# A change to a kernel

A Trainium2 kernel in raw Bass. Each change is traced through the code before it is run; then its result is given, and at the end why.

## The inputs

From the reference program:

~~~python
D_MODEL = 1024
BATCH = 1
SEQ = 512
DEPTH = 1
CHUNK = 64
N_META = 16
Q_BLOCK = 128
N_PAD = Q_BLOCK - N_META
PREFIX = N_PAD + N_META
MIX_WIDTH = D_MODEL
RET_HEADS = 4
RET_DV = (MIX_WIDTH // 2) // RET_HEADS
RET_DK = RET_DV // 2
FOX_HEADS = 8
FOX_DH = (MIX_WIDTH // 2) // FOX_HEADS
D_FF = 2816
CONV_W = 3
ROPE_BASE = 10000.0
EPS = 1e-6
NEG = -1e30
RET_QK = RET_HEADS * RET_DK
RET_V = RET_HEADS * RET_DV
FOX_W = FOX_HEADS * FOX_DH
SPLIT_POINTS = (RET_QK, 2 * RET_QK, 2 * RET_QK + RET_V, 2 * RET_QK + 2 * RET_V,
                2 * RET_QK + 2 * RET_V + FOX_W, 2 * RET_QK + 2 * RET_V + 2 * FOX_W,
                2 * RET_QK + 2 * RET_V + 3 * FOX_W)
IN_WIDTH = 2 * RET_QK + 2 * RET_V + 3 * FOX_W + FOX_HEADS
GRID_W = 64
CTX_LEN = 256
N_HEADS = 16
Q_RANK = 256
KV_RANK = 128
NOPE_DIM = 64
ROPE_DIM = 32
V_DIM = 64
ROPE_THETA = 10000.0
ATTN_SCALE = (NOPE_DIM + ROPE_DIM) ** -0.5
CONV_CH = D_MODEL
CONV_WIDTH = 31
CONV_HALF = CONV_WIDTH // 2
def setup_inputs(seed=0):
    out = dict(first_inputs(seed))
    for name, value in second_inputs(seed + 1).items():
        if name != "x":
            out[name + "_2"] = value
    return out
def setup_inputs(seed=0):
    import zlib
    import numpy as np
    out = dict(_drawn_inputs(seed))
    spreads = {}
    factors = {'ret_norm_g': 3.005,
     'conv_b': 2.776,
     'ctx_2': 3.897,
     'norm1_g_2': 6.185,
     'q_norm_g_2': 8.0,
     'kv_norm_g_2': 8.0,
     'conv_b_2': 42.561,
     'conv_ln_g_2': 27.794,
     'conv_ln_b_2': 51.421,
     'final_g_2': 8.187,
     'norm2_g_2': 4.949}
    for name, (base, spread) in spreads.items():
        noise = np.random.default_rng([zlib.crc32(name.encode()), seed]).standard_normal(out[name].shape)
        drawn = base * np.exp(spread * noise) if base else spread * noise
        out[name] = __import__('jax').numpy.asarray(drawn.astype(out[name].dtype))
    for name, factor in factors.items():
        out[name] = (out[name] * factor).astype(out[name].dtype)
    return out
~~~

## The kernel

This version passes the check below. Parts that the changes do not touch are left out, as marked.

~~~python
from collections import namedtuple
from contextlib import ExitStack
from itertools import chain as chained
import numpy as np
import concourse.bass as bass
from concourse import mybir
from concourse.alu_op_type import AluOpType as ALU
ACT = mybir.ActivationFunctionType
F32 = mybir.dt.float32
BF16 = mybir.dt.bfloat16
U32 = mybir.dt.uint32
AX_X = mybir.AxisListType.X
AX_XY = mybir.AxisListType.XY
P = 128
SEQ, D = 512, 1024
KC = D // P
NT = SEQ // P
META, PREFIX = 16, 128
NK = META + SEQ
HALF = NK // 2
EPS = 1e-6
NEG = -1e30
RH, RDK, RDV, CHUNK = 4, 64, 128, 64
FH, FDH = 8, 64
F = 2816
NF = F // P
CTX = 256
NKV = SEQ + CTX
KH = NKV // 2
KT = NKV // P
AH, NOPE, ROPE, VD = 16, 64, 32, 64
QK = NOPE + ROPE
TAPS = 31
EDGE = TAPS // 2
LEAD = 2
NA = LEAD + SEQ
NAH = NA // 2
PH, TOPK, NKEY = 8, 16, 128
NEXP = NKEY * NKEY
# ... lines 40 to 46 stand in the diff
               dw_w=TAPS * KC, dw_b=KC, ln_g=KC, ln_b=KC, cond=2 * KC, b_mod=6 * KC)
def column_places():
    at, places = 0, {}
    for name, n in COLUMNS.items():
        places[name] = (at, at + n)
        at += n
    return places, at
class Tally:
    def __init__(self, sem):
        self.sem, self.n = sem, 0
    def up(self):
        self.n += 1
        return self.sem
    def now(self):
        return self.sem, self.n
class Use:
    def __init__(self, at, pair, filled, out, before, reads, empty):
        self.at, self.pair, self.filled, self.out, self.empty = at, pair, filled, out, empty
        self.before, self.free = before, (out, before + reads)
        self.full = []
    def fill(self):
        sem = self.filled.up()
        self.full.append(self.filled.now())
        return sem
    def after(self, n):
        return self.out, self.before + n
class Psum:
    def __init__(self, tensor, filled, out):
        self.tensor, self.filled, self.out = tensor, filled, out
        self.count, self.at, self.held, self.of, self.emptied = [0] * 8, 0, set(), {}, [None] * 8
        self.own = {}
    def bank(self, n, among):
        if among:
            at = self.own.get(among, 0)
            at += at % n
            self.own[among] = at + n
            return 2 * among[at // 2 % len(among)] + at % 2
        while self.at % n or (self.at % 8) // 2 in self.held:
            self.at += 1
        self.at += n
        return (self.at - n) % 8
    def use(self, key, reads=1, n=1, among=None):
        b = self.bank(n, among)
        empty = [e for e in dict.fromkeys(self.emptied[b:b + n]) if e]
        u = Use(b // 2, self.tensor[:, b:b + n, :], self.filled[b], self.out[b], self.count[b], reads, empty)
        self.count[b] += reads
        self.emptied[b:b + n] = [u.free] * n
        self.of[key] = u
        return u
class Ring:
    def __init__(self, n):
        self.order, self.at, self.loads, self.before, self.turns = list(range(n)), 0, [0] * n, [None] * n, []
    def turn(self, load=True):
        b = self.order[self.at % len(self.order)]
        self.at += 1
        self.loads[b] += load
        self.turns.append((b, self.loads[b], self.before[b]))
        self.before[b] = len(self.turns) - 1
        return self.before[b]
def halves(ap):
    return ap.rearrange("p (a n) -> p a n", a=2)
def tiles():
    return [(NT, META, 0)] + [(j, P, META + j * P) for j in range(NT)]
def flat(ap):
    return ap.rearrange("p h k -> p (h k)")
class Kernel:
    def mod_unit(self, m):
        return 8 + 2 * m
    def weight(self, unit):
        return self.wring[self.ring.turns[unit][0]]
    def arrived(self, unit):
        b, loads, before = self.ring.turns[unit]
        return self.sem.ld_weights[b], 16 * loads
    def picks(self, b):
        return self.order[b][2] * TOPK
    def picks_before(self, b):
        return sum(self.picks(n) for n in range(b))
    def groups(self, b):
        n = self.picks(b)
# ... lines 126 to 132 stand in the diff
        for b, (i, h0, nh) in enumerate(self.order):
            for j0, size in self.groups(b):
                for _ in range(size):
                    pick = len(self.taken)
                    if self.by_pool(pick):
                        on_pool += 1
                        self.taken.append((self.sem.pooled, on_pool))
                    else:
                        on_tensor += 1
                        self.by_tensor.append(pick)
                        self.taken.append((self.sem.picked, on_tensor))
            if h0 + nh == PH:
                on_tensor += i < 2
                self.tile_done.append((self.sem.picked, on_tensor))
    def all_taken(self, n):
        return [max(t for t in self.taken[:n] if t[0] is sem) for sem in (self.sem.picked, self.sem.pooled) if any(t[0] is sem for t in self.taken[:n])]
    def steps(self, b):
        return 2 if self.picks(b) < 4 * TOPK or b == 4 else 1
# ... lines 151 to 168 stand in the diff
        return self.qT[r // 8][:, (r % 8) * 2 * P:(r % 8 + 1) * 2 * P]
Work = namedtuple("Work", "cq ckv rope Q turn V probs probsT")
def memory(k):
    nc = k.nc
    base = -(-nc.sbuf_base // 64) * 64
    def at(name, word, shape, dt=F32):
        return nc.alloc_sbuf_tensor_at(name, shape, dt, offset=base + 4 * word)
    k.ident = at("ident", 0, [P, P])
    k.ident16 = at("ident16", 128, [P, P], BF16)
    k.ones = at("ones", 192, [P, P])
    k.eps = at("eps", 320, [P, 1])
    k.places, n_columns = column_places()
    k.cols = at("cols", 328, [P, n_columns])
    k.x = at("x", 784, [P, NT, D])
    k.spare_row = at("spare_row", 4880, [P, D])
    k.stat = at("stat", 5904, [P, 3, 8])
    k.wring = [at(f"weights{i}", 5928 + UNIT * i, [P, UNIT]) for i in range(3)]
    k.xm = k.spare_row[0:META, :]
    k.mixedT = at("mixedT", 18216, [P, KC, NK])
    k.xnT = at("xnT", 22440, [P, KC, NK])
    k.rv = at("rv", 26664, [P, NT + 1, RH * RDV])
    k.fv = at("fv", 29224, [P, NT + 1, FH * FDH])
    k.rqk = at("rqk", 31784, [P, 4, NK])
    k.fqk = at("fqk", 33896, [P, 8, NK])
    k.silu_rg = at("silu_rg", 38120, [P, RH, NK])
    k.xn1 = at("xn1", 40232, [P, NT, D])
    k.xnm1 = at("xnm1", 44328, [META, D])
    k.scratch1 = at("scratch1", 45352, [P, D])
    k.raw = [at(f"raw{i}", 40232 + NK * i, [P, NK]) for i in range(2)]
    k.turned = [at(f"turned{i}", 41288 + NK * i, [P, NK]) for i in range(2)]
    k.wide = [at(f"wide{i}", 42344 + NK * i, [P, NK]) for i in range(2)]
    scoresT0 = at("scoresT0", 43400, [P, NT + 1, NK])
    k.scoresT = [scoresT0[:], k.xnT[:, 0:NT + 1, :]]
    k.swap1 = at("swap1", 46376, [P, P])
    k.wff = at("wff", 46504, [P, KC, FH])
    k.fb = at("fb", 46568, [FH, 1])
    k.sel = at("sel", 46576, [FH, FH, P])
    k.diag = at("diag", 47600, [P, RH, P])
    k.causal = at("causal", 48112, [P, P])
# ... lines 208 to 262 left out
    BH = PH // 2
# ... lines 264 to 266 left out
    k.subkeys = at("subkeys", 25384, [P, 2 * PH, NKEY])
# ... lines 268 to 271 left out
    k.top = at("top", 52264, [P, 2 * BH, TOPK])
    k.topi = at("topi", 52392, [P, 2 * BH, TOPK], U32)
    k.topf = at("topf", 52520, [P, 2 * BH, TOPK])
    k.best = at("best", 52648, [P, BH, TOPK])
    k.besti = at("besti", 52712, [P, BH, TOPK], U32)
    k.part = at("part", 52776, [P, 2, BH, TOPK], U32)
    k.partf = at("partf", 52904, [P, 2, BH, TOPK])
    k.picked = at("picked", 53032, [P, 2, BH, TOPK])
    k.gsum = at("gsum", 53160, [P, 2, BH])
    k.count16 = at("count16", 53168, [P, TOPK])
    picks = BH * TOPK
    small = [328 + picks * i for i in range(7)] + [128]
    k.expert = [at(f"expert{i}", small[i], [P, picks], U32) for i in range(2)]
    k.gate = [at(f"gate{i}", small[2 + i], [P, BH, TOPK]) for i in range(2)]
# ... lines 286 to 291 left out
def tensor_program(k):
# ... lines 293 to 304 left out
        unit = k.ring.turn()
# ... lines 306 to 332 left out
    def in_projection():
        for key, dst in (("rv", k.rv), ("fv", k.fv)):
# ... lines 335 to 341 left out
            k.ring_done[unit] = u.full[-1]
        pe.wait_ge(s.ld_mixer, 64)
        project("forget", k.wff, 0, k.xnT, FH)
        unit, w = weights(KC, 512)
        for j in range(4):
            u = project(("rqk", j), w, j * P, k.xnT)
            k.ring_done[unit] = u.full[-1]
# ... lines 349 to 353 left out
        unit, w = weights(KC, 512)
        for j in range(RH):
            u = project(("rg", j), w, j * P, k.xnT)
        k.ring_done[unit] = u.full[-1]
        for half in range(2):
# ... lines 359 to 361 left out
            k.ring_done[unit] = u.full[-1]
    def retention():
        def scores(h):
            rows = slice((h % 2) * RDK, (h % 2) * RDK + RDK)
# ... lines 366 to 403 left out
    def fox():
# ... lines 405 to 409 left out
        def scores(c):
# ... lines 411 to 416 left out
            rows = [slice(0, FDH), slice(FDH, P)]
# ... lines 418 to 444 left out
        def values(p):
# ... lines 446 to 448 left out
            for j, n, at in tiles()[1:] + tiles()[:1]:
                for h in (2 * p, 2 * p + 1):
                    rows = slice((h % 2) * FDH, (h % 2) * FDH + FDH)
# ... lines 452 to 456 left out
            for h in (2 * p, 2 * p + 1):
                rows = slice((h % 2) * FDH, (h % 2) * FDH + FDH)
# ... lines 459 to 477 left out
    def out_projection():
# ... lines 479 to 481 left out
        for half in range(2):
# ... lines 483 to 486 left out
            k.ring_done[unit] = u.full[-1]
# ... lines 488 to 495 left out
    def ffn_up():
# ... lines 497 to 502 left out
        for u_ in range(NF // 2):
# ... lines 504 to 516 left out
            k.ring_done[unit] = u.full[-1]
            k.ring.turn()
            mod_finish(u_)
    def ffn_down():
        splits = [(0, 8), (8, 16), (16, NF)]
        for half in range(2):
# ... lines 523 to 525 left out
            for n, (f0, f1) in enumerate(splits):
# ... lines 527 to 539 left out
                k.ring_done[unit] = u.full[-1] if n == len(splits) - 1 else None
                if n < len(splits) - 1:
                    last.then_inc(s.down_read)
                    k.ring_done[unit] = (s.down_read, 2 * half + n + 1)
# ... lines 544 to 550 left out
    def conv_in():
        for i in range(NT):
            pe.wait_ge(*ps.of["hT", i].free)
        for u_ in range(4):
# ... lines 555 to 561 left out
            k.ring_done[unit] = u.full[-1]
        for u_ in range(3):
            gates(u_)
    def gates(u_):
        unit, w = weights(KC, 512)
# ... lines 567 to 569 left out
        k.ring_done[unit] = u.full[-1]
    def latents_and_norm():
        unit, w = weights(KC, 416)
# ... lines 573 to 592 left out
        k.ring_done[unit] = u.full[-1]
# ... lines 594 to 599 left out
    def conv_out():
        for u_ in range(2):
# ... lines 602 to 609 left out
            k.ring_done[unit] = u.full[-1]
# ... lines 611 to 619 left out
    def attention(g):
# ... lines 621 to 630 left out
        def queries(q, parts):
# ... lines 632 to 635 left out
            if q == AH // 4 - 1 and v == 3:
                k.ring_done[unit_q] = u.full[-1]
# ... lines 638 to 642 left out
        def value_rows(p):
# ... lines 644 to 648 left out
            if p == AH // 2 - 1:
                k.ring_done[unit_kv] = u.full[-1]
# ... lines 651 to 663 left out
            last.then_inc(u.fill())
        def transposes(c):
            L = my.probs[c % len(my.probs)]
            u = take(("a_t", g, c), n=2, among=for_turned)
            pe.wait_ge(s.a_p, 32 * g + c + 1)
            for j in range(KT):
                last = pe.transpose(u.pair[:, j // 3, (j % 3) * P:(j % 3 + 1) * P], L[:, j * P:(j + 1) * P], ident[:])
            last.then_inc(u.fill())
        def values(p):
            V, PT = my.V[p % len(my.V)], my.probsT[p % len(my.probsT)]
            u = take(("a_v", g, p), among=for_rest)
            pe.wait_ge(*ps.of["v", g, p].free)
            for c in range(4 * p, 4 * p + 4):
                pe.wait_ge(*ps.of["a_t", g, c].free)
            for j in range(KT):
                for a in range(2):
                    last = pe.matmul(u.pair[a * VD:(a + 1) * VD, 0, 0:PAIR], V[:, j, a * VD:(a + 1) * VD], PT[:, j, a * PAIR:(a + 1) * PAIR],
                                     start=j == 0, stop=j == KT - 1)
            last.then_inc(u.fill())
            return u
        queries(0, range(4))
        yield
        keys(0)
        yield
        yield from k.gap(2)
        for c in range(len(items) + 4):
            if g and 0 <= c - 3 < len(items):
                transposes(c - 3)
            if c < len(items):
                h, i = items[c]
                scores(c)
                if c % 4 == 1 and h + 2 < AH:
                    keys(h // 2 + 1)
                if c % 4 == 2 and h // 4 + 1 < AH // 4:
                    queries(h // 4 + 1, (0, 1) if c % 8 == 2 else (2, 3))
            if g == 0 and 0 <= c - 3 < len(items):
                transposes(c - 3)
            if c >= 4 and c % 4 == 0:
                value_rows(c // 4 - 1)
# ... lines 703 to 713 stand in the diff
                n = 4 * u_ + v
                u = take(("o", g, n))
                for c in range(KC):
# ... lines 717 to 726 stand in the diff
            unit, w = weights(KC, 512)
            if half == 0:
                pe.wait_ge(s.merged, KC * (g + 1))
            for i in tiles_:
                u = take(("out2", half, i))
                for c in range(KC):
# ... lines 733 to 743 stand in the diff
            unit, w = weights(KC, 512)
            for v in range(4):
                u = take(("pq", g, 4 * u_ + v))
# ... lines 747 to 757 stand in the diff
        yield from k.gap(2)
        yield from out2(g, tiles_)
        yield from k.gap(4)
        for i in tiles_:
            pe.wait_ge(s.h2, i + 1)
            turn(("h2T", i), k.h2[:, i, :])
            yield "turn"
        yield from k.gap(2)
        yield from queries2(g, tiles_)
    def mod_row(i):
        u = take(("row", i), n=2)
        pe.wait_ge(s.spread, i + 1)
        for a in range(2):
            last = pe.matmul(u.pair[:, a, :], k.ones[:], k.spare_row[:, a * 512:(a + 1) * 512], start=True, stop=True)
        last.then_inc(u.fill())
    def first_tile():
# ... lines 774 to 786 stand in the diff
        if b == 0:
            pe.wait_ge(s.ld_sub, 16)
        for u_ in range(nh // 2):
            u = take(("route", b, u_), among=(1,) if 0 < b < 4 else None)
            for r in range(2 * h0 + 4 * u_, 2 * h0 + 4 * u_ + 4):
                pe.wait_ge(*ps.of["pq", i // 2, r].free)
                last = pe.matmul(u.pair[:, 0, (r % 4) * P:(r % 4 + 1) * P], k.q(r, i), k.subkeys[:, r, :], start=True, stop=True)
            last.then_inc(u.fill())
    def peer():
        late = chained(attention(1), dense(1))
        pick = n = 0
        for b, (i, h0, nh) in enumerate(k.order):
            last_batch = h0 + nh == PH
            if h0 == 0:
                acc = take(("peer", i), n=2, among=(i % 2,))
                ps.held.add(acc.at)
            for g, (j0, size) in enumerate(k.groups(b)):
                for j in range(j0, j0 + size):
                    slot, loads, before = k.gathers[pick]
                    if not k.by_pool(pick):
                        pe.wait_ge(s.diag, n + 1)
                        pe.wait_ge(s.ld_slot[slot], 16 * loads)
                        for half in range(2):
                            last = pe.matmul(acc.pair[:, half, :], k.diags[n % 8], k.slots[slot][:, D + half * 512:D + (half + 1) * 512],
                                             start=h0 == 0 and j == 0, stop=i > 1 and last_batch and j == nh * TOPK - 1)
                        last.then_inc(s.picked)
                        n += 1
                    pick += 1
                if g == k.route_begins(b) and b + 1 < len(k.order):
                    route(b + 1)
                next(late, None)
            if last_batch and i < 2:
                pe.wait_ge(*max(t for t in k.taken[:pick] if t[0] is s.pooled))
                for half in range(2):
                    last = pe.matmul(acc.pair[:, half, :], ident[:], k.sums[i][:, half * 512:(half + 1) * 512], start=False, stop=True)
                last.then_inc(s.picked)
            if last_batch:
                ps.held.discard(acc.at)
    norm1()
# ... lines 826 to 838 left out
def scalar_program(k):
# ... lines 840 to 1061 left out
    def attention(g):
# ... lines 1063 to 1080 left out
            if g == 0 and p == 1:
                act.wait_ge(s.hold_merged, 16)
            act.activation(halves(K[0:NOPE, 0, :]), u.pair[0:NOPE, :, 0:KH], ACT.Copy)
            act.activation(halves(K[0:NOPE, 1, :]), u.pair[NOPE:P, :, 0:KH], ACT.Copy).then_inc(u.out)
        def value_rows(p):
            n = len(my.V)
            if p >= n:
                act.wait_ge(*of["a_v", g, p - n].full[-1])
            copy_out(("v", g, p), my.V[p % n].rearrange("p (a j) n -> p a (j n)", a=2), of["v", g, p].pair[:, :, 0:KH])
        scale2 = QK ** -0.5
        def exps(c):
            n = len(my.probs)
            L, st = my.probs[c % n], k.mstat[:, c % 4, :]
            if c >= n:
                act.wait_ge(*of["a_t", g, c - n].full[-1])
            act.wait_ge(s.a_nm, 32 * g + c + 1)
            copy_out(("a_s", g, c), halves(L), of["a_s", g, c].pair[:, :, 0:KH], ACT.Exp, bias=st[:, 1:2], scale=scale2, accum_out=st[:, 2:3])
        def transposes(c):
            h, i = items[c]
            n = len(my.probsT)
            if c >= 4 * n and c % 4 == 0:
                act.wait_ge(*of["a_v", g, c // 4 - n].full[-1])
            at = h % 2 * PAIR + i % 2 * P
            copy_out(("a_t", g, c), my.probsT[c // 4 % n][:, :, at:at + P].rearrange("p (a j) t -> p a j t", a=2),
                     of["a_t", g, c].pair[:, :, 0:KH].rearrange("p a (j t) -> p a j t", t=P))
        queries(0)
        yield
        keys(0)
        yield
        yield from k.gap(2)
        for c in range(len(items) + 4):
            if c < len(items):
                h, i = items[c]
                exps(c)
                if c % 4 == 1 and h + 2 < AH:
                    keys(h // 2 + 1)
                if c % 8 == 2 and h // 4 + 1 < AH // 4:
                    queries(h // 4 + 1)
            if 0 <= c - 3 < len(items):
                transposes(c - 3)
# ... lines 1121 to 1126 stand in the diff
    def rows():
        act.wait_ge(*of["a_v", 0, AH // 2 - 1].full[-1])
        load(k.final[:], "norm2_g", s.ld_norm2)
        load(k.subkeys[:], "sub_keys", s.ld_sub)
        load(k.count16[:], "count16", s.ld_count)
        for i in range(NT):
            copy_out(("row", i), halves(k.mod_rows[i]), of["row", i].pair)
            if i == 1:
                hold("rows", of["row", i].free, s.hold_rows)
        act.wait_ge(s.hold_merged, 16)
        act.dma_start(k.work[1].rope, A["rope2"][:, :, PAIR:SEQ]).then_inc(s.ld_rope2, 16)
# ... lines 1138 to 1145 stand in the diff
                rstd(("norm4", tiles_[n]), k.x[:, tiles_[n], :], P, tiles_[n], k.h2[:, tiles_[n], :])
            yield
        for i in tiles_:
            turn(("h2T", i), k.grouped[:, g, :, (i % 2) * P:(i % 2 + 1) * P], [k.ones[:, 0:1]] * KC)
# ... lines 1150 to 1156 stand in the diff
        i, h0, nh = k.order[b]
        if b:
            act.wait_ge(s.gated, b)
        for u_ in range(nh // 2):
            copy_out(("route", b, u_), k.scores[:, 4 * u_:4 * u_ + 4, :].rearrange("p r k -> p (r k)"), of["route", b, u_].pair[:, 0, :])
        for _ in range(12 + (k.steps(b - 1) if b else 0)):
            yield
        g = flat(k.gate[b % 2][:, 0:nh, :])
        act.wait_ge(s.gate_logits, b + 1)
        act.activation(g, g, ACT.Exp).then_inc(s.gate_exp)
        yield
    def finish_tile(i):
        yield
        yield
        act.wait_ge(s.x5, i + 1)
        rstd(("last", i), k.x[:, i, :], P, i, k.h2[:, i, :])
        yield
    def first_tile():
        rows()
# ... lines 1176 to 1182 stand in the diff
            pass
    def peer():
        late = k.lagging(chained(attention(1), dense(1)))
        pick = group = n = 0
        for b, (i, h0, nh) in enumerate(k.order):
            beside = k.beside(b, 2, finish_tile, route)
            cf, hid = k.coef[b % 2], k.hidden[b % 2]
            for j0, size in k.groups(b):
                group += 1
                act.wait_ge(s.hidden, group)
                act.activation(cf[:, j0:j0 + size], hid[:, j0:j0 + size], ACT.Gelu).then_inc(s.gelu)
                act.wait_ge(s.coef, group)
                for j in range(j0, j0 + size):
                    if not k.by_pool(pick):
                        if n > 7:
                            act.wait_ge(*k.taken[k.by_tensor[n - 8]])
                        act.activation(k.diags[n % 8], k.ident[:], ACT.Copy, scale=cf[:, j:j + 1]).then_inc(s.diag)
                        n += 1
                    else:
                        slot, loads, before = k.gathers[pick]
                        row = k.slots[slot][:, D:2 * D]
                        act.wait_ge(s.ld_slot[slot], 16 * loads)
                        act.activation(row, row, ACT.Copy, scale=cf[:, j:j + 1]).then_inc(s.scaled)
                    pick += 1
                for _ in range(k.steps(b)):
                    next(beside, None)
                next(late, None)
            for _ in beside:
                pass
        for _ in finish_tile(NT - 1):
            pass
    loads()
    norm1()
    in_projection()
    retention()
    fox()
    ffn_up()
    ffn_down()
    conv_in()
    latents_and_norm()
# ... lines 1223 to 1227 left out
def vector_program(k):
# ... lines 1229 to 1235 left out
    def turn(key, dst, scale, shift=None):
        u = of[key]
        dve.wait_ge(*u.full[0])
        for c in range(4):
            part = u.pair[:, 0, c * P:(c + 1) * P]
            if shift:
                ins = dve.tensor_scalar(dst[:, c, :], part, scale[c], shift[c], ALU.mult, ALU.add)
            else:
                ins = dve.tensor_scalar(dst[:, c, :], part, scale[c], None, ALU.mult)
# ... lines 1245 to 1358 left out
    def out_projection():
        for half in range(2):
            cut = slice(half * 512, (half + 1) * 512)
            for i, n, at in tiles():
                u = of["out", half, i]
                dst = k.xm[:, cut] if i == NT else k.x[:, i, cut]
                dve.wait_ge(*u.full[-1])
                dve.tensor_tensor(dst, dst, u.pair[0:n, 0, :], ALU.add).then_inc(u.out)
    def mod_sums(m):
        unit = k.mod_unit(m)
# ... lines 1369 to 1380 left out
        k.ring_done[unit] = (s.mod_sum, q + 1)
# ... lines 1382 to 1415 left out
    def ffn_down():
# ... lines 1417 to 1428 left out
        for half in range(2):
            cut = slice(half * 512, (half + 1) * 512)
            for i in range(NT):
                u = of["down", half, i // 2]
                dve.wait_ge(*u.full[i % 2])
                dve.tensor_tensor(k.x[:, i, cut], k.x[:, i, cut], u.pair[:, i % 2, :], ALU.add).then_inc(u.out)
# ... lines 1435 to 1444 left out
    def conv_in():
        def convolve(channels):
            step = {}
            for n in channels:
                dve.wait_ge(*of["glu_y", n].free)
            for j in range(TAPS):
                for n in channels:
# ... lines 1452 to 1454 left out
                    else:
                        dve.wait_ge(*step[n])
                        ins = dve.scalar_tensor_tensor(acc, src, col(k, "dw_w", j * KC + n), acc, ALU.mult, ALU.add)
                        ins.then_inc(v.up() if j < TAPS - 1 else s.conv)
                    step[n] = v.now()
# ... lines 1460 to 1487 left out
    def query_norm():
# ... lines 1489 to 1493 left out
        for x in range(2):
            for g in range(2):
                cut = slice(g * PAIR, (g + 1) * PAIR)
                ins = dve.scalar_tensor_tensor(k.work[g].cq[:, x, :], k.cq[:, x, cut], col(k, "q_g", x), root[:, cut], ALU.mult, ALU.mult)
# ... lines 1498 to 1515 left out
    def attention(g):
        my, items = k.work[g], k.heads_order[g]
        scale2 = QK ** -0.5
        if g:
            dve.wait_ge(*of["pq", 0, 2 * PH - 1].full[-1])
            dve.wait_ge(s.hold_rows, 16)
            dve.wait_ge(s.hold_sig, 16)
            dve.wait_ge(s.ld_rope2, 48)
        def queries(q):
            same, cross = my.turn
            for part, n in ((same, 0), (cross, 1)):
                u = of["q", g, q, 2 + n]
                dve.wait_ge(*u.full[-1])
                dve.tensor_tensor(part, u.pair[:, 0, 0:PAIR], my.rope[:, n, :], ALU.mult).then_inc(u.out)
                dve.wait_ge(*u.free)
            for j in range(4):
                ins = dve.tensor_tensor(my.Q[(4 * q + j) % 8][R, :], same[j * ROPE:(j + 1) * ROPE, :], cross[j * ROPE:(j + 1) * ROPE, :], ALU.add)
            ins.then_inc(s.q_rope)
        def maxima(c):
            u, st = of["a_s", g, c], k.mstat[:, c % 4, :]
            dve.wait_ge(*u.full[-1])
            dve.tensor_reduce(st[:, 0:1], u.pair[:, :, 0:KH], AX_XY, ALU.max).then_inc(v.up())
            dve.wait_ge(*v.now())
            dve.tensor_scalar(st[:, 1:2], st[:, 0:1], -scale2, None, ALU.mult).then_inc(s.a_nm)
        def weights(c):
            L, st = my.probs[c % len(my.probs)], k.mstat[:, c % 4, :]
            dve.wait_ge(*of["a_s", g, c].free)
            dve.reciprocal(st[:, 3:4], st[:, 2:3]).then_inc(v.up())
            dve.wait_ge(*v.now())
            dve.tensor_scalar(L, L, st[:, 3:4], None, ALU.mult).then_inc(s.a_p)
        def values(p):
            u = of["a_v", g, p]
            dve.wait_ge(*u.full[-1])
            dve.tensor_copy(k.heads[:, 2 * g:2 * g + 2, p, :], u.pair[:, 0, 0:PAIR].rearrange("p (i n) -> p i n", i=2)).then_inc(u.out)
        queries(0)
        yield
        yield from k.gap(3)
        for c in range(len(items) + 4):
            if c < len(items):
                h, i = items[c]
                maxima(c)
                if c % 8 == 6 and h // 4 + 1 < AH // 4:
                    queries(h // 4 + 1)
            if 0 <= c - 1 < len(items):
                weights(c - 1)
# ... lines 1561 to 1566 stand in the diff
        if g and n == 0:
            dve.wait_ge(s.back_sig, 16)
            dve.wait_ge(s.back_merged, 16)
        dve.wait_ge(*u.full[-1])
        dve.tensor_tensor(gate, u.pair[:, 0, 0:PAIR], gate, ALU.mult).then_inc(u.out)
        dve.wait_ge(*u.free)
        dve.tensor_tensor(both, both, gate, ALU.add).then_inc(s.merged)
    def add_out2(half, i):
        u, cut = of["out2", half, i], slice(half * 512, (half + 1) * 512)
        dve.wait_ge(*u.full[-1])
        dve.tensor_tensor(k.h2[:, i, cut], u.pair[:, 0, :], k.g1[:, cut], ALU.mult).then_inc(u.out)
        dve.wait_ge(*u.free)
        dve.tensor_tensor(k.x[:, i, cut], k.x[:, i, cut], k.h2[:, i, cut], ALU.add).then_inc(s.x4)
    def norm4(i):
        r = inverse(P, i, ("norm4", i))
        dve.scalar_tensor_tensor(k.h2[:, i, :], k.x[:, i, :], r, k.sc2, ALU.mult, ALU.mult).then_inc(v.up())
        dve.wait_ge(*v.now())
        dve.tensor_tensor(k.h2[:, i, :], k.h2[:, i, :], k.sh2, ALU.add).then_inc(s.h2)
# ... lines 1585 to 1591 stand in the diff
        if g:
            dve.wait_ge(s.back_x, 16)
# ... lines 1594 to 1600 stand in the diff
            dve.wait_ge(s.back_norm, 16)
        for n in range(4):
            if 0 < n <= len(tiles_):
                norm4(tiles_[n - 1])
            yield
# ... lines 1606 to 1612 stand in the diff
        dve.tensor_tensor(k.spare_row[:].rearrange("p (c n) -> p c n", c=KC), k.ident[:].unsqueeze(1).to_broadcast([P, KC, P]),
                          k.modc[:, 0, (2 + i) * KC:(3 + i) * KC].unsqueeze(2).to_broadcast([P, KC, P]), ALU.mult).then_inc(s.spread)
    def first_tile():
        seen = 0
# ... lines 1617 to 1625 stand in the diff
                dve.scalar_tensor_tensor(k.sc2, k.sc2, 1.0, k.final[:], ALU.add, ALU.mult).then_inc(s.gain2)
                dve.wait_ge(s.gain2, 1)
        for _ in route(0):
            pass
    def top16(n, row, left, values, index):
        for r in range(n):
            dve.max(values[:, r, 0:8], row(r)).then_inc(v.up())
        done = v.now()
        yield
        dve.wait_ge(*done)
        for r in range(n):
            dve.max_index(index[:, r, 0:8], values[:, r, 0:8], row(r)).then_inc(v.up())
        yield
        for r in range(n):
            dve.match_replace(left(r), values[:, r, 0:8], row(r), LOW).then_inc(v.up())
        done = v.now()
        yield
        dve.wait_ge(*done)
        for r in range(n):
            dve.max(values[:, r, 8:16], left(r)).then_inc(v.up())
        done = v.now()
        yield
        dve.wait_ge(*done)
        for r in range(n):
            dve.max_index(index[:, r, 8:16], values[:, r, 8:16], left(r)).then_inc(v.up())
        done = v.now()
        yield
        dve.wait_ge(*done)
    def route(b):
        i, h0, nh = k.order[b]
        grid = [P, nh, TOPK, TOPK]
        top, topi, topf = (t[:, 0:2 * nh, :] for t in (k.top, k.topi, k.topf))
        best, besti = k.best[:, 0:nh, :], k.besti[:, 0:nh, :]
        part, partf, picked = (t[:, :, 0:nh, :] for t in (k.part, k.partf, k.picked))
        cand_rows, rest_rows = k.cand[:, 0:nh], k.rest[:, 0:nh]
        cand, rest = (t.rearrange("p h (a b) -> p h a b", a=TOPK) for t in (cand_rows, rest_rows))
        g, e = k.gate[b % 2][:, 0:nh, :], k.expert[b % 2][:, 0:nh * TOPK]
        yield
        for u_ in range(nh // 2):
            dve.wait_ge(*of["route", b, u_].free)
        yield from top16(2 * nh, lambda r: k.scores[:, r, :], lambda r: k.left[:, r, :], top, topi)
# ... lines 1667 to 1672 left out
        yield from top16(nh, lambda r: cand_rows[:, r, :], lambda r: rest_rows[:, r, :], best, besti)
# ... lines 1674 to 1676 left out
        dve.tensor_tensor(g, best, best[:, :, 0:1].to_broadcast([P, nh, TOPK]), ALU.subtract).then_inc(s.gate_logits)
        dve.tensor_scalar(flat(part[:, 0]), flat(besti), 4, None, ALU.logical_shift_right).then_inc(v.up())
        dve.tensor_scalar(flat(part[:, 1]), flat(besti), 15, None, ALU.bitwise_and).then_inc(v.up())
        dve.wait_ge(*v.now())
        dve.tensor_copy(partf, part).then_inc(v.up())
# ... lines 1682 to 1705 left out
        dve.tensor_tensor(g, g, k.gsum[:, 1, 0:nh].unsqueeze(2).to_broadcast([P, nh, TOPK]), ALU.mult).then_inc(s.gated)
# ... lines 1707 to 1718 left out
    def peer():
        late = k.lagging(chained(attention(1), dense(1)))
        pick = group = 0
        for b, (i, h0, nh) in enumerate(k.order):
            beside = k.beside(b, 3, finish_tile, route)
            hid, cf, g = k.hidden[b % 2], k.coef[b % 2], flat(k.gate[b % 2][:, 0:nh, :])
            for j0, size in k.groups(b):
                group += 1
                cut = slice(j0, j0 + size)
                for j in range(j0, j0 + size):
                    at, loads, before = k.gathers[pick]
# ... lines 1730 to 1732 left out
                    pick += 1
# ... lines 1734 to 1737 left out
                dve.tensor_tensor(cf[:, cut], cf[:, cut], g[:, cut], ALU.mult).then_inc(s.coef)
                for _ in range(k.steps(b)):
                    next(beside, None)
                next(late, None)
            for _ in beside:
                pass
        for _ in finish_tile(NT - 1):
            pass
    norm1()
    in_projection()
    retention()
    fox()
    out_projection()
    ffn_up()
    ffn_down()
    conv_in()
    layer_norm()
    conv_out()
    for _ in attention(0):
        pass
    first_tile()
    peer()
def gpsimd_program(k):
    pool, s, of = k.nc.gpsimd, k.sem, k.psum.of
    pool.memset(k.ones[:], 1.0).then_inc(s.ones)
    pool.memset(k.eps[:], EPS).then_inc(s.ones)
    pool.wait_ge(*of["up_b", NF - 1].free)
    pool.wait_ge(*of["mod", 15].full[-1])
    pool.memset(k.padded[:, :, 0:EDGE], 0.0).then_inc(s.pad)
    pool.memset(k.padded[:, :, EDGE + SEQ:], 0.0).then_inc(s.pad)
    pool.wait_ge(s.kr, 1)
    pool.wait_ge(s.feature, 3)
    pool.tensor_copy(k.K[0][R, 1, :], k.kr[R, :]).then_inc(s.kr_copied)
    pool.wait_ge(s.hold_merged, 16)
    for a in range(2):
        pool.tensor_copy(k.K[1][R, a, :], k.kr[R, :]).then_inc(s.kr_copied)
    pool.wait_ge(s.kr_copied, 3)
    pool.wait_ge(s.hold_sig, 16)
    pool.tensor_copy(k.work[1].ckv, k.ckv).then_inc(s.ckv_moved)
    pool.wait_ge(s.ckv_moved, 1)
    def add_row(pick):
        i, row = pick // (PH * TOPK), k.slots[k.gathers[pick][0]][:, D:2 * D]
        pool.wait_ge(s.scaled, k.taken[pick][1])
        if pick % (PH * TOPK) == 3:
            if i == 0:
                pool.wait_ge(s.hold_norm, 16)
                pool.wait_ge(s.h2, 2)
            else:
                pool.wait_ge(*of["a_v", 1, AH // 2 - 1].full[-1])
            pool.tensor_copy(k.sums[i][:], row).then_inc(s.pooled)
        else:
            pool.tensor_tensor(k.sums[i][:], k.sums[i][:], row, ALU.add).then_inc(s.pooled)
    pick = 0
    for b, (i, h0, nh) in enumerate(k.order):
        pool.wait_ge(s.expert, b + 1)
        for j in range(nh * TOPK):
            slot, loads, before = k.gathers[pick]
            if before is not None:
                if k.by_pool(before):
                    add_row(before)
                pool.wait_ge(*k.taken[before])
            elif slot == 0:
                pool.wait_ge(*of["out2", 0, 1].full[-1])
            elif slot > 5 and slot % 2 == 0:
                pool.wait_ge(*k.ring_done[k.ring.before[slot // 2 - 3]])
            pool.indirect_dma_start(k.slots[slot], None, k.A["experts"], bass.IndirectOffsetOnAxis(ap=k.expert[b % 2][:, j:j + 1], axis=0))\
                .then_inc(s.ld_slot[slot], 16)
            pick += 1
def sync_program(k):
    sp, s, A = k.nc.sync, k.sem, k.A
    ring = [0]
    def weights(name, unit, n=UNIT):
        buffer, loads, before = k.ring.turns[ring[0]]
        ring[0] += 1
        if before is not None:
            sp.wait_ge(*k.ring_done[before])
        sp.dma_start(k.wring[buffer][:, 0:n], A[name][unit][:, 0:n]).then_inc(s.ld_weights[buffer], 16)
    for i in range(NT):
        sp.dma_start(k.x[:, i, :], A["x"][i * P:(i + 1) * P, :]).then_inc(s.ld_x[i], 16)
    sp.dma_start(k.xm, A["meta"]).then_inc(s.ld_meta, 16)
    weights("w_in_v", 0)
    weights("w_in_v", 1)
    weights("w_in_t", 0)
    for j in range(4):
        if j > 1:
            sp.wait_ge(s.rqk, j - 1)
        sp.dma_start(k.rope1[j % 2][:], A["rope1"][j]).then_inc(s.ld_rope1[j % 2], 16)
    for unit in range(1, 4):
        weights("w_in_t", unit)
    for unit in range(2):
        weights("w_out", unit)
    weights("w_mod", 0)
    for unit in range(NF // 2):
        weights("w_up", unit)
        weights("w_mod", unit + 1)
    for unit in range(6):
        weights("w_down", unit, (6 if unit % 3 == 2 else 8) * 512)
    for unit in range(1, 8):
# ... lines 1836 to 1838 left out
    for unit in range(2):
# ... lines 1840 to 1848 left out
        for unit in range(2):
# ... lines 1850 to 1857 left out
        for unit in range(2):
# ... lines 1859 to 1862 left out
        for unit in range(4):
# ... lines 1864 to 1873 left out
def program(nc, A, out):
    with ExitStack() as stack:
# ... lines 1876 to 1885 left out
        k.ring, k.ring_done, k.rooted = Ring(3), {}, {}
        k.late = [[0, 1], [2, 3]]
        k.logits = k.wide + k.turned
        k.fox_items = [(h + a, *tile) for h in range(0, FH, 2) for tile in tiles() for a in range(2)]
        k.heads_order = [[(h + a, i) for h in range(0, AH, 2) for i in tiles_ for a in range(2)] for tiles_ in k.late]
# ... lines 1891 to 1896 left out
        for pick in range(PH * TOPK * NT):
            slot = pick % 6 if pick < NARROW else (pick - NARROW) % 10
            count[slot] += 1
            k.gathers.append((slot, count[slot], busy.get(slot)))
            busy[slot] = pick
        k.count_picks()
        sums = [(half, i) for tiles_ in k.late for half in range(2) for i in tiles_]
# ... lines 1904 to 1909 left out
def constants():
# ... lines 1911 to 1953 left out
    c["count16"] = np.repeat(np.arange(TOPK, dtype=np.float32)[None], P, axis=0)
# ... lines 1955 to 1964 left out
def arrange(i):
# ... lines 1966 to 2001 left out
    uq = np.concatenate([part.reshape(256, -1) for part in (uq[:, :, 0:NOPE], uq[:, :, NOPE:], uq[:, :, NOPE:][:, :, other])], axis=1)
# ... lines 2003 to 2010 left out
    a["sub_keys"] = f["sub_keys_2"][0].reshape(2 * PH, NKEY, P).transpose(2, 0, 1)
    a["experts"] = np.concatenate([f["u_experts_2"][0], f["v_experts_2"][0]], axis=1)
    return {k: np.ascontiguousarray(v) for k, v in a.items()}
def kernel(**inputs):
    import concourse.bacc as bacc
    from concourse.bass_utils import run_bass_kernel_spmd
# ... lines 2017 to 2024 left out
~~~

## The check

Each version is built for the chip and then run in the instruction-level simulator with its race detector on. The run must end, and the outputs must be finite and agree with the reference within bounds. A version can fail by a data race, a semaphore race, a deadlock, NaN or inf, wrong values, a read of memory that it has not written, or a refusal by the build. The simulator fills memory that was never written with NaN and refuses most reads of bytes that still belong to an earlier tile.

## Change 1, to the kernel above

~~~diff
--- before.py
+++ after.py
@@ -40,7 +40,7 @@
 UNIT = 4096
 BANK = 512
 LOW = -3.0e38
-NARROW = 352
+NARROW = 256
 R = slice(NOPE, QK)
 PAIR = 2 * P
 COLUMNS = dict(attn_g=KC, ret_g=RH, ffn_g=KC, conv_w=3 * NF, conv_b=NF, norm1_g=KC, q_g=2, kv_g=1,
@@ -126,7 +126,7 @@
         pairs = [(j, 2) for j in range(0, n, 2)]
         return pairs[:-1] + [(n - 2, 1), (n - 1, 1)] if b == len(self.order) - 1 else pairs
     def by_pool(self, pick):
-        return pick < 2 * PH * TOPK and pick % 4 == 3 and pick % (PH * TOPK) < PH * TOPK - 16
+        return pick < 2 * PH * TOPK and pick % 2 == 1 and pick % (PH * TOPK) < PH * TOPK - 16
     def count_picks(self):
         self.taken, self.by_tensor, self.tile_done = [], [], []
         on_tensor = on_pool = 0
@@ -151,18 +151,19 @@
     def finishes(self, b):
         return b > 0 and self.order[b - 1][1] + self.order[b - 1][2] == PH
     def route_begins(self, b):
-        return 13 if b == 4 else 3 if self.finishes(b) else 0
+        return 4 if b == 4 else 3 if self.finishes(b) else 0
     def beside(self, b, behind, finish_tile, route):
         ends = finish_tile(self.order[b - 1][0]) if self.finishes(b) else ()
         rest = (self.route_begins(b) + behind) * self.steps(b) - (3 if self.finishes(b) else 0)
         return chained(ends, range(rest), route(b + 1) if b + 1 < len(self.order) else ())
     def gap(self, n):
         return range(n)
+    def breath(self, g, c):
+        return range(g * (c % 2))
     def lagging(self, steps):
         return chained(range(2), steps)
     def dense_steps(self, g):
-        n = len(self.late[g])
-        return (KC + 2 * 4 + 2 * PH + 1) * n + 8
+        return KC + 4 * 2 + 2 * PH + 2 + 8
     def q(self, r, tile):
         return self.q_group(0, r)[:, tile % 2 * P:(tile % 2 + 1) * P]
     def q_group(self, g, r):
@@ -703,11 +704,12 @@
             if c >= 4 and c % 4 == 3:
                 u = values((c - 4) // 4)
             yield
+            yield from k.breath(g, c)
         if g == 0:
             k.ring_done[k.lent] = u.full[-1]
         yield from k.gap(2)
     def merge(g, tiles_):
-        cut, part = slice(tiles_[0], tiles_[-1] + 1), KC // len(tiles_)
+        cut = slice(tiles_[0], tiles_[-1] + 1)
         for u_ in range(2):
             unit, w = weights(KC, 512)
             for v in range(4):
@@ -717,10 +719,8 @@
                     if n == 0:
                         pe.wait_ge(*ps.of["a_v", g, c].free)
                     last = pe.matmul(u.pair[:, 0, 0:len(tiles_) * P], w[:, c, v * P:(v + 1) * P], k.heads[:, cut, c, :], start=c == 0, stop=c == KC - 1)
-                    if c == KC - 1:
-                        last.then_inc(u.fill())
-                    if c % part == part - 1:
-                        yield "o"
+                last.then_inc(u.fill())
+                yield "o"
             k.ring_done[unit] = u.full[-1]
     def out2(g, tiles_):
         for half in range(2):
@@ -733,11 +733,10 @@
                     last = pe.matmul(u.pair[:, 0, :], k.grouped[:, g, c, (i % 2) * P:(i % 2 + 1) * P], w[:, c, :], start=c == 0, stop=c == KC - 1)
                     if c == KC - 1:
                         last.then_inc(u.fill())
-                    if c % 2:
+                    if c % 4 == 3:
                         yield "out2"
             k.ring_done[unit] = u.full[-1]
     def queries2(g, tiles_):
-        part = KC // len(tiles_)
         for i in tiles_:
             pe.wait_ge(*ps.of["h2T", i].free)
         for u_ in range(4):
@@ -747,11 +746,9 @@
                 for c in range(KC):
                     last = pe.matmul(u.pair[:, 0, 0:len(tiles_) * P], w[:, c, v * P:(v + 1) * P], k.grouped[:, g, c, :],
                                      start=c == 0, stop=c == KC - 1)
-                    if c == KC - 1:
-                        last.then_inc(u.fill())
-                        k.ring_done[unit] = u.full[-1]
-                    if c % part == part - 1:
-                        yield "pq"
+                last.then_inc(u.fill())
+                k.ring_done[unit] = u.full[-1]
+                yield "pq"
     def dense(g):
         tiles_ = k.late[g]
         yield from merge(g, tiles_)
@@ -774,13 +771,13 @@
         seen = {}
         for step in dense(0):
             seen[step] = seen.get(step, 0) + 1
-            if step == "o" and seen[step] % 4 == 0:
-                mod_row(seen[step] // 4 - 1)
-            if step == "o" and seen[step] == 2 * KC:
+            if step == "o" and seen[step] % 2 == 0:
+                mod_row(seen[step] // 2 - 1)
+            if step == "o" and seen[step] == KC:
                 k.ring.order, k.ring.at = [2, 0, 1, 0], 0
-            if step == "out2" and seen[step] == 2 * KC:
+            if step == "out2" and seen[step] == KC:
                 k.ring.order, k.ring.at = [1, 0], 0
-            if step == "pq" and seen[step] == 8:
+            if step == "pq" and seen[step] == 4:
                 route(0)
     def route(b):
         i, h0, nh = k.order[b]
@@ -1121,6 +1118,7 @@
             if c >= 4 and c % 4 == 0:
                 value_rows(c // 4 - 1)
             yield
+            yield from k.breath(g, c)
         if g:
             load(k.final[:], "final_g", s.ld_final2)
         yield from k.gap(2)
@@ -1138,8 +1136,7 @@
         hold("norm", (s.gain2, 1), s.hold_norm)
     def dense(g):
         tiles_ = k.late[g]
-        yield from k.gap(KC * len(tiles_) + 2)
-        yield from k.gap(KC * len(tiles_))
+        yield from k.gap(KC + 2 + 4 * len(tiles_))
         for n in range(4):
             if n < len(tiles_):
                 act.wait_ge(s.x4, k.x4_count[1, tiles_[n]])
@@ -1150,7 +1147,6 @@
             yield
         yield from k.gap(2)
         for r in range(2 * PH):
-            yield from k.gap(len(tiles_) - 1)
             copy_out(("pq", g, r), k.q_group(g, r), of["pq", g, r].pair[:, 0, 0:len(tiles_) * P])
             yield
     def route(b):
@@ -1176,7 +1172,7 @@
         seen = 0
         for _ in dense(0):
             seen += 1
-            if seen == k.dense_steps(0) - 24:
+            if seen == k.dense_steps(0) - 12:
                 routing = route(0)
                 next(routing)
         for _ in routing:
@@ -1561,6 +1557,7 @@
             if c >= 4 and c % 4 == 3:
                 values((c - 4) // 4)
             yield
+            yield from k.breath(g, c)
         yield from k.gap(2)
     def merge(g, n):
         u, gate, both = of["o", g, n], k.sig_a[:, g, n, :], k.grouped[:, g, n, :]
@@ -1585,7 +1582,6 @@
     def dense(g):
         tiles_ = k.late[g]
         for n in range(KC):
-            yield from k.gap(len(tiles_) - 1)
             merge(g, n)
             yield
         yield from k.gap(2)
@@ -1594,7 +1590,7 @@
             dve.wait_ge(s.back_rows, 16)
         for half in range(2):
             for i in tiles_:
-                yield from k.gap(3)
+                yield from k.gap(1)
                 add_out2(half, i)
                 yield
         if g:
@@ -1606,7 +1602,7 @@
         for i in tiles_:
             turn(("h2T", i), k.grouped[:, g, :, (i % 2) * P:(i % 2 + 1) * P], [k.ones[:, 0:1]] * KC)
             yield
-        yield from k.gap(2 + 2 * PH * len(tiles_))
+        yield from k.gap(2 + 2 * PH)
     def mod_row(i):
         if i:
             dve.wait_ge(*of["row", i - 1].full[-1])
@@ -1617,9 +1613,9 @@
         mod_row(0)
         for _ in dense(0):
             seen += 1
-            if seen in (4, 8, 12):
-                mod_row(seen // 4)
-            if seen == 2 * KC:
+            if seen in (2, 4, 6):
+                mod_row(seen // 2)
+            if seen == KC:
                 dve.wait_ge(s.ld_norm2, 16)
                 for i in range(NT):
                     dve.wait_ge(*of["row", i].free)
~~~

### Trace

1. The hunks, in order.
- `NARROW` 352 to 256: gather slots switch from `pick % 6` to `(pick - NARROW) % 10` at pick 256.
- `by_pool`: `pick % 4 == 3` becomes `pick % 2 == 1`; touches `k.taken`, `s.pooled`, `s.scaled`, `s.picked`, `k.sums`.
- `route_begins(4)` 13 to 4; new `breath`; `dense_steps` becomes 8+8+16+2+8 = 42.
- Tensor: `breath` in `attention`; `merge`, `out2`, `queries2` yield half as often; `first_tile` thresholds halved.
- Scalar: `breath`; `dense` gaps shortened; route start at `dense_steps(0) - 12`.
- Vector: `breath`; `dense` gaps shortened; `mod_row` at steps 2, 4, 6; `seen == KC`.
- `gpsimd_program` is unchanged but consumes `by_pool` through `add_row`.

2. Step counts of `dense`, two tiles.
Tensor: 8 "o", gap 2, out2 2 halves × 2 tiles × 2 = 8, gap 4, 2 turns, gap 2, 16 "pq": 42.
Scalar: gap 8+2+8 = 18, 4, 2, 2, 16: 42.
Vector: 8, 2, 4 × (1+1) = 8, 4, 2, 18: 42.
All equal `dense_steps`. Scalar starts `route(0)` at step 30 = 26 + 4, the fourth "pq", as on tensor. `mod_row(0..3)` on tensor falls at "o" 2, 4, 6, 8; vector produces `spread` for rows 1..3 at steps 2, 4, 6, one interval ahead. The counts line up.

3. Which picks go to the pool. `PH * TOPK` = 128. Old set: 3, 7, …, 111 and 131, …, 239. New set: 1, 3, 5, …, 111 and 129, 131, …, 239. The first pool pick of each tile is now local index 1, not 3.

4. `add_row` initialises on a fixed index:
`if pick % (PH * TOPK) == 3:` … `pool.tensor_copy(k.sums[i][:], row)`, otherwise `pool.tensor_tensor(k.sums[i][:], k.sums[i][:], row, ALU.add)`.
Does an add now come before the copy? `add_row(before)` is called when a slot is reused. With six slots, pick 6 has `before` 0 (tensor), pick 7 has `before` 1, which is by pool: `add_row(1)`. `1 % 128 != 3`, so it takes the add branch and reads and writes `k.sums[0]`. Pick 9 calls `add_row(3)`, which copies over it. The contribution of pick 1 is lost; the same happens to pick 129 (added at pick 135, overwritten by pick 131 at pick 137). One gated expert row out of 128 disappears for every token in tiles 0 and 1, and picks at low index belong to the best-ranked entries of head 0.

5. Waits in front of `add_row(1)`. The copy branch carries `pool.wait_ge(s.hold_norm, 16)` and `pool.wait_ge(s.h2, 2)` for tile 0. Their place shows that `k.sums[0]` overlays bytes that a hold DMA reads out and that `norm4` uses; the allocation of `k.sums` is left out. The add branch has only `pool.wait_ge(s.scaled, k.taken[1][1])`, value 1. Is the guard implied? `s.scaled` 1 comes from the scalar engine in `peer`, after scalar `dense(0)`, whose turns follow the tensor turns that waited `s.h2` 1 and 2; so `s.h2 >= 2` is implied. `s.hold_norm` is a DMA completion; the only other printed candidate is `s.back_norm` for g = 1, much later. The Trainium skill, DMA: Bandwidth & Descriptors, states that only the completion semaphore tells that a DMA's data has moved. No printed wait on `s.hold_norm` precedes `add_row(1)`, so its write into `k.sums[0]` is unordered with the hold DMA's read. The body of `hold` is left out. The bytes have been written earlier under another use, so an unwritten read is the less likely report.

6. Tile 1. The copy branch waits `of["a_v", 1, AH // 2 - 1].full[-1]`, the last values matmul of `attention(1)`: `k.sums[1]` overlays attention buffers of group 1. `add_row(129)` at pick 135 has no such wait. Where does `attention(1)` stand then? Tensor `late` advances once per group of two picks. Steps: 2 + gap 2 = 4, then each c costs 1 + (c % 2). c runs 0..35; `values(7)` is at c = 35, reached after 4 + 35 + 17 = 56 yields, so in the 57th `next`, after pick 113. `s.scaled` for pick 129 comes from scalar group 65. Scalar lags by 2 steps and has finished its own attention loop at step 60, but `value_rows` and `transposes` wait only on earlier `a_v`. Scalar at group 65 waits `k.taken[k.by_tensor[n - 8]]`; at pick 128, n = 56 + 16 = 72, n − 8 = 64 is pick 120, issued after `values(7)`. MATMULs complete in program order per the Trainium skill, TensorE: Matmul & The Clock Gate, so this path orders it. Tile 1 has no race here, only the lost row.

7. Does the wait at pick 137 deadlock? It needs `values(7)` at pick 113 on tensor, which needs gathers up to 115 only. It is met.

8. Pool add after add. `add_row(p)` is followed by `pool.wait_ge(*k.taken[before])`, its own `s.pooled` count, so consecutive adds on `k.sums` are ordered. Counts: pick 1 is pooled 1, pick 3 pooled 2, up to 56 for tile 0 and 112 for tile 1. With six slots odd picks are always followed in the slot by a later pick, so adds come in pick order; pick 239 is added at pick 245, before the switch at 256. Tensor's wait for the largest `pooled` at pick 128 needs `add_row(111)` at pick 117, which is reachable.

9. `NARROW` = 256. Slots 6 and 8 are first used at picks 262 and 264 and wait `k.ring_done[k.ring.before[slot // 2 - 3]]`, the last two weight units read in `queries2(1)`. Tensor `late`: attention takes 4 + 36 + 18 + 2 = 60 steps, dense 42, total 102 groups, pick 204. The last "pq" is issued before pick 262, so no cycle. The last vector/scalar steps at 104 also fall before pick 256. `route(5)` needs `pq` of group 1; `k.order` is left out, and with `route_begins(4)` tied to it the check cannot be finished from the printed lines. Slots 0..5 at picks 256..261 have `before` 252, 253, 254, 255, 250, 251, all tensor picks, in reach.

10. Moved `last.then_inc(u.fill())` in `merge` and `queries2`: still on the c = 7 matmul, once per use. `k.ring_done[unit]` ends at the same value.

11. Weighing. The interleave counts agree across engines and no deadlock shows. The certain fault is `add_row(1)` taking the add branch: the contribution of picks 1 and 129 is lost, which gives wrong values at the end. Earlier in the run, the same instruction writes `k.sums[0]` without the `s.hold_norm` wait that the copy branch needs, and the race detector would report that against the hold DMA before any output is compared. The forecast is a data race on `k.sums[0]`, with wrong values as the next outcome if an omitted wait already covers `hold_norm`.

Verdict before the run: it fails with a data race (chance of passing: 5 in 100).

### Result

The version read memory that it had not written, or went out of bounds.

~~~text
RuntimeError: Attempt to read data for sbuf tensor sums0_155 (id: 112) accessed memory that's potentially conflicting with
  - hcT_98 (line 176, 
~~~

## Trying a fix

Step 4 of the trace found this fault: pick 1 takes the add branch. The refused read of `sums0_155` is that add's input, before any copy; its bytes still belong to `hcT_98`. The message is cut after that name. The same line mishandles pick 129 on `k.sums[1]`.

~~~diff
--- before.py
+++ after.py
@@ -1775,5 +1775,5 @@
         i, row = pick // (PH * TOPK), k.slots[k.gathers[pick][0]][:, D:2 * D]
         pool.wait_ge(s.scaled, k.taken[pick][1])
-        if pick % (PH * TOPK) == 3:
+        if pick % (PH * TOPK) == 1:
             if i == 0:
                 pool.wait_ge(s.hold_norm, 16)
~~~

Picks 1 and 129 now copy, so each sum is written before its first add, and the copies' waits come first on the in-order pool program. Those waits move from picks 9 and 137 to picks 7 and 135; `values(7)` needs gathers only to pick 115, so no cycle shows. The pooled counts stay the same. The remaining risk lies in left-out restore waits, overlays and `k.order`, with the earlier `NARROW` and `route_begins(4)`; a pass is likelier than not. Chance of passing: 80 in 100.

The patched version passed the check.

The run confirms that the refused read is gone and that no further fault was hidden behind it; the patched version was not run on a chip. The patch cures the fault. It gives up no part of the change and adds no wait: the two copies' waits only stand at picks 7 and 135. `NARROW`, `route_begins(4)` and the shorter gaps passed together, not each alone. The literal 1 must still follow `by_pool` by hand.

## Why change 1 failed

The deciding rule comes from the check's description: most reads of bytes that still belong to an earlier tile are refused, whatever waits precede them. Before the change, `pick % 4 == 3` made local index 3 the first pool pick, so the fixed test and the predicate agreed.

The code shows harm on a chip too: the late copies overwrite the sums, so the rows gathered for picks 1 and 129 are lost. The size of that error was not run.

The trace in hindsight. Step 4 found the cause. Step 5 then set the read aside: "The bytes have been written earlier under another use, so an unwritten read is the less likely report." It assumed that a write under any name makes a read legal. The check asks whether the bytes have been written as `k.sums[0]`, and `add_row(1)` reads them before any printed instruction has done so.

Step 11 ranked a possible race on `s.hold_norm` above the read of `k.sums[0]` by the same instruction, which comes before the copy in the pool's own program order. Its fallback, wrong values, was also false as an outcome, since the refused read stops the run before any output is compared. That race was not reported, and a run that stopped at the read does not decide whether it was there; in the patched version the first pool pick of tile 0 takes the copy branch with its waits, so the question does not arise.

Step 6, "only the lost row", is incomplete: `add_row(129)` at pick 135 likewise reads `k.sums[1]` before its first write. The counts in steps 2, 3, 6, 8 and 9 recount correctly.

To carry over. When a change alters the predicate that selects which iterations feed an accumulator, recompute the first selected index and compare it with any hard-coded "first time, copy" test in unchanged code. If an add reaches an overlaid buffer before its first write under its own name, the simulator refuses that read, and this ranks above a race that is only possible.
